# A change to a kernel

A Trainium2 kernel in raw Bass. Each change is traced through the code before it is run; then its result is given, and at the end why.

## The inputs

From the reference program:

~~~python
D_MODEL = 2048
BATCH = 1
SEQ = 256
DEPTH = 1
N_MEM = 256
BRANCH_W = 1024
N_BRANCH = 3
CHUNK = 128
SG_GROUPS = 8
SG_GROUP_W = BRANCH_W // SG_GROUPS
SSM_GROUP_W = 16
SSM_GROUPS = BRANCH_W // SSM_GROUP_W
SSM_STATE = 64
XA_HEADS = 4
XA_HEAD_DIM = BRANCH_W // XA_HEADS
N_IN = 7 * BRANCH_W + N_BRANCH * D_MODEL
EPS = 1e-6
DT_MIN = 1e-3
DT_MAX = 1e-1
EIG_CLIP = 1e-4
N_MIXERS = 2
GRID_W = 64
N_HEADS = 16
HEAD_DIM = D_MODEL // N_HEADS
WIN_H_MAX = 8
WIN_W = 16
CONV_WIDTH = 31
D_FF = 4 * D_MODEL
N_CONV_LAYERS = (DEPTH + N_MIXERS - 1) // N_MIXERS
N_NA_LAYERS = DEPTH // N_MIXERS
NORM_EPS = 1e-5
_drawn_inputs = setup_inputs
def setup_inputs(seed=0):
    out = dict(first_inputs(seed))
    for name, value in second_inputs(seed + 1).items():
        if name != "x":
            out[name + "_2"] = value
    return out
def setup_inputs(seed=0):
    import zlib
    import numpy as np
    out = dict(_drawn_inputs(seed))
    spreads = {}
    factors = {'mem_norm_g': 8.0,
     'sg_ln_g': 18.998,
     'sg_ln_b': 64.0,
     'ssm_a_re': 64.0,
     'ssm_a_im': 27.88,
     'ssm_log_dt': 28.112,
     'ssm_b_re': 38.296,
     'ssm_b_im': 38.296,
     'ssm_c_re': 37.992,
     'ssm_c_im': 38.536,
     'glu_w': 16.614,
     'glu_b': 64.0,
     'norm_mix_g_2': 6.061,
     'norm_ffn_g_2': 3.997,
     'final_norm_g_2': 7.809,
     'conv_b_pw1_2': 6.134,
     'conv_b_dw_2': 10.161,
     'conv_ln_g_2': 5.571,
     'conv_ln_b_2': 6.591,
     'conv_b_pw2_2': 4.078,
     'sg_b': 3.342}
    for name, (base, spread) in spreads.items():
        noise = np.random.default_rng([zlib.crc32(name.encode()), seed]).standard_normal(out[name].shape)
        drawn = base * np.exp(spread * noise) if base else spread * noise
        out[name] = __import__('jax').numpy.asarray(drawn.astype(out[name].dtype))
    for name, factor in factors.items():
        out[name] = (out[name] * factor).astype(out[name].dtype)
    return out
~~~

## The kernel

This version passes the check below. Parts that the changes do not touch are left out, as marked.

~~~python
import math
from contextlib import ExitStack
import numpy as np
import concourse.bass as bass
from concourse import mybir
F32 = mybir.dt.float32
F32R = mybir.dt.float32r
I32 = mybir.dt.int32
ALU = mybir.AluOpType
ACT = mybir.ActivationFunctionType
AX = mybir.AxisListType.X
T = 256
RAW, WN = 7, 4
# ... lines 14 to 26 left out
        self.banks, self.before, self.members = [], [], ()
        self.end = self.half = self.comb = self.evac = self.col = self.grp = 0
# ... lines 29 to 143 left out
STEP, JOBS = plan()
NC = len(STEP)
ENDED = {}
for _j in JOBS:
    if _j.kind != "G":
        ENDED.setdefault(_j.end, []).append(_j)
AT = {(j.stage, j.t): j for j in JOBS}
def end(stage, t):
    return AT[stage, t].end
def first(stage, t=0):
    return next(c for c in range(NC) if STEP[c][0] is AT[stage, t])
P1, P1_END = first("p1g"), end("cv", 15)
def ended(c, stage):
    return next((j for j in ENDED.get(c, ()) if j.stage == stage), None)
PLAIN = {c for c in range(NC) if STEP[c][0].kind == "C"}
ON_POOL = {c for c in range(4, 32, 2)} | (set(range(P1, P1_END + 12)) - set(range(P1_END, P1_END + 3)) -
                                             PLAIN)
LOW_V, LOW_G, HIGH = {}, {}, {}
for _c in range(NC):
# ... lines 163 to 171 stand in the diff
Q_ORDER = (3, 0, 1, 2)
LN_V, Z = 48, 55
ATT = 112
GELU, GELU_STEP = 168, 11
# ... lines 176 to 178 left out
    def wait_ge(self, sem, v):
        if self.seen.get(id(sem), 0) < v:
            self.e.wait_ge(sem, v)
            self.seen[id(sem)] = v
    def own(self):
        self.n += 1
        return 1
# ... lines 186 to 189 left out
def taps_plan():
    lanes, nxt, done, have, at, n_done = {}, 0, set(), 0, {}, 0
    def batch(c):
        nonlocal nxt, n_done
        n = 0
        while True:
# ... lines 196 to 231 left out
POST = end("out", 15)
HIGH_POST = range(POST + 3, POST + 11)
LN2 = P1_END
LAST_PAD = end("gt", 15)
HIGH_LN = range(LN2 + 4, LN2 + 10)
# ... lines 237 to 239 left out
def _build(nc, a, out, ctx):
    def sem(name):
        return ctx.enter_context(nc.semaphore(name))
# ... lines 243 to 265 left out
    Xf = tiles("Xf", o_X, 16)
    Mf = tiles("Mf", o_M, 16)
    cst = at("cst", o_C, NCONST)
    o = o_C + NCONST * 4
    ones = at("ones", o, 128)
# ... lines 271 to 277 left out
    uT = tiles("uT", o_F + 8 * K1, 8)
# ... lines 279 to 281 left out
    sq0 = tiles("sq0", o_YB, 16)
# ... lines 283 to 297 left out
    KT = tiles("KT", o_X + 8 * K1, 8)
# ... lines 299 to 310 left out
    dg = at("dg", o_F + 35 * K1, 512).rearrange("p (n t) -> p n t", n=4)
    unit = at("unit", o_F + 37 * K1, 128)
    bank = [ctx.enter_context(nc.psum_tensor(f"bank{i}", [128, 512], F32))[:, :] for i in range(8)]
    hp0 = HiLo(Yr[:, 0:32, :], 16)
    hp = HiLo(Hr, 16)
    mp = HiLo(Yr[:, 0:32, :], 16)
# ... lines 317 to 324 left out
    hid = HiLo(Yr[:, 0:32, :], 16)
    sums = small[:, 0:4].rearrange("p (c g) -> p c g", c=2)
    stat = small[:, 4:16]
# ... lines 328 to 333 stand in the diff
        return cst[:, off:off + 1]
    def cvs(name):
        off, width = C_OFF[name]
# ... lines 337 to 343 left out
    s_raw = [sem(f"s_raw{i}") for i in range(RAW)]
    s_cst0, s_cst, s_bc, s_sg, s_out = sem("s_cst0"), sem("s_cst"), sem("s_bc"), sem("s_sg"), sem("s_out")
    s_x = [sem(f"s_x{i}") for i in range(4)]
    s_mem = [sem(f"s_mem{i}") for i in range(4)]
    s_xa = [sem(f"s_xagain{i}") for i in range(4)]
    s_v, s_a, s_p = sem("s_v"), sem("s_a"), sem("s_p")
# ... lines 350 to 359 stand in the diff
                                               sem("s_cy"), sem("s_s5y"))
    s_gq, s_gpoly, s_gth, s_gy, s_gph, s_gpl = (sem("s_gq"), sem("s_gpoly"), sem("s_gth"), sem("s_gy"),
                                                sem("s_gph"), sem("s_gpl"))
# ... lines 363 to 385 left out
    def kept(j):
        return None if j.kind == "C" else {"au": scr[2 * j.t % 4], "ag": scr[(2 * j.t + 1) % 4], "g0": scr[j.t % 4], "xg": scr[j.t % 4],
                "g2": scr[j.t % 2], "b2": scr[2 + j.t % 2], "g1": Xf[:, j.t % 16, :], "glu": scr[j.t % 4],
                "bg": scr[j.t % 4], "b1": scr[j.t % 4], "bx": uT[:, j.t % 8, :], "q": qT[:, j.t % 8, :],
                "k": KT[:, j.t % 8, :], "b0": Mf[:, j.t % 16, :], "out": scrB[j.t % 2], "a": scrB[2 * j.t % 8],
                "gt": scrB[(2 * j.t + 1) % 8], "up": scrB[j.t % 8]}[j.stage]
    def done(w, j):
        if j.grp:
            w.wait_ge(s_grp, j.grp)
        else:
            w.wait_ge(s_mm, j.end)
# ... lines 397 to 400 left out
    def conv_done(w, ts):
        w.wait_ge(s_conv, sum(t <= max(ts) for t in ON_DVE))
        for t in ON_PE:
            if t in ts:
                w.wait_ge(s_evac, AT["cv", t].evac)
    def sync(e):
        w = Waits(e)
        def chunk(c):
            j, i = STEP[c]
            e.dma_start(raw[:, c % RAW, :], a[j.name][j.idx, i, :, :]).then_inc(s_raw[c % RAW], 16)
        def shift(t):
            i = ON_PE.index(t)
            w.wait_ge(s_pad, t + 1)
            e.dma_start(a["padded"][i, :, :], wide[i]).then_inc(s_away, 16)
            w.wait_ge(s_away, 16 * (i + 1))
            for r in range(4):
                e.dma_start(shifted[i][32 * r:32 * r + 32, :, :], a["padded"][i, :, :].rearrange(
# ... lines 418 to 432 stand in the diff
            if c + RAW - 1 < NC:
                w.wait_ge(s_mm, c)
                chunk(c + RAW - 1)
# ... lines 436 to 438 left out
            if c in (1, 3, 5, 7):
                i = c // 2
                e.dma_start(Mf[:, 4 * i:4 * i + 4, :], a["memT"][:, 4 * i:4 * i + 4, :]).then_inc(s_mem[i], 16)
# ... lines 442 to 449 left out
            if c >= OUT - 10 and (c - OUT + 10) % 4 == 0 and c < OUT + 6:
                i = (c - OUT + 10) // 4
                w.wait_ge(s_mg, 32 + 4 * i + 4)
                e.dma_start(Xf[:, 4 * i:4 * i + 4, :], a["xT"][:, 4 * i:4 * i + 4, :]).then_inc(s_xa[i], 16)
        for i in range(4):
            w.wait_ge(s_fin, i + 1)
            e.dma_start(out[:, 4 * i:4 * i + 4, :], Xf[:, 4 * i:4 * i + 4, :]).then_inc(s_out, 16)
        w.wait_ge(s_out, 64)
    def gpsimd(e):
        w = Waits(e)
        def low(c):
            if c not in ON_POOL:
                return
            w.wait_ge(s_hi, HIGH[c])
            if c >= P1 + 3:
                w.wait_ge(s_rstd, 4)
            if c >= P1_END + 3:
                w.wait_ge(s_wide, 3)
            e.tensor_tensor(wl[:, c % RAW, :], raw[:, c % RAW, :], wh[:, c % WN, :].bitcast(F32),
                            ALU.subtract).then_inc(s_low_g, 1)
# ... lines 470 to 490 left out
        e.affine_select(out=ident, in_=ident, compare_op=ALU.not_equal, fill=1.0, base=0, pattern=[[-1, 128]],
                        channel_multiplier=1).then_inc(s_id, 1)
        for c in range(1, NC):
            if c + 3 < NC:
                low(c + 3)
# ... lines 496 to 510 left out
    def scalar(e):
        w = Waits(e)
        def high(c):
            if c in PLAIN:
                return
            w.wait_ge(s_raw[c % RAW], 16 * (c // RAW + 1))
            if c >= WN:
                w.wait_ge(s_mm, c - WN + 1)
            e.activation(wh[:, c % WN, :], raw[:, c % RAW, :], ACT.Copy).then_inc(s_hi, 1)
# ... lines 520 to 525 stand in the diff
        def gated(j, n, pair, **kw):
            s = kept(j)
            w.wait_ge(s_comb, j.comb)
            e.activation(s, s, ACT.Silu).then_inc(s_sil, 1)
            w.wait_ge(s_gm, n + 1)
            e.activation(pair.hi[:, j.t, :], s, ACT.Copy, **kw).then_inc(s_gh, 1)
        def evac(j):
            t = j.t
# ... lines 534 to 540 stand in the diff
                w.wait_ge(s_ml, 8)
                for i in range(2):
# ... lines 543 to 548 stand in the diff
                w.wait_ge(s_z, 4)
                for i in range(2):
                    e.activation(Vn[:, i, t * 512:t * 512 + 512], bank[j.banks[i]], ACT.Copy).then_inc(s_evac, 1)
            elif j.stage == "au":
# ... lines 553 to 555 left out
            elif j.stage == "ag":
# ... lines 557 to 559 left out
                w.wait_ge(s_mm, end("v", 1))
                gated(j, t, ya)
            elif j.stage in ("g0", "g2", "g1"):
# ... lines 563 to 576 left out
                w.wait_ge(s_comb, j.comb)
                e.activation(kept(j), kept(j), ACT.Tanh, scale=0.5).then_inc(s_gate, 1)
            elif j.stage == "b0":
                w.wait_ge(s_gm, 8)
                half(j, Mf[:, t, :])
# ... lines 582 to 621 left out
            elif j.stage == "a":
                done(w, j)
                w.wait_ge(s_rstd, 4)
# ... lines 625 to 638 left out
            elif j.stage == "cv":
                w.wait_ge(s_mm, j.end)
# ... lines 641 to 643 left out
            elif j.stage == "p2":
                if t == 0:
                    e.preload_act_table(ACT.Sqrt)
                w.wait_ge(s_comb, j.comb)
                e.activation(h2.hi[:, t, :], Xf[:, t, :], ACT.Copy, scale=cv("ffn", t)).then_inc(s_h2h, 1)
                if t >= 8:
                    w.wait_ge(s_fqs, t - 7)
                e.activation(scrB[t % 8], Xf[:, t, :], ACT.Square).then_inc(s_fq, 1)
            elif j.stage == "up":
# ... lines 653 to 660 left out
                e.activation(hid.hi[:, t % 16, :], kept(j), ACT.Copy).then_inc(s_hidh, 1)
            elif j.stage == "dn" and t >= 48:
                w.wait_ge(s_comb, j.comb)
# ... lines 664 to 667 left out
                e.activation(scrB[t % 8], Xf[:, t - 48, :], ACT.Square).then_inc(s_oq, 1)
        def softmax(c):
# ... lines 670 to 676 left out
            elif i < 10 and i % 5 == 4:
                w.wait_ge(s_tr, n + 1)
                w.wait_ge(s_mm, end("v", 1))
                e.activation(pT[:, :, s * 128:s * 128 + 128], bank[7][:, 256:512].rearrange("p (m t) -> p m t", m=2),
                             ACT.Copy).then_inc(s_pt, 1)
            elif i >= 10:
                n = 2 * h + i - 10
                w.wait_ge(s_pv, n + 1)
                e.activation(qT[:, n, :], bank[7][:, 0:T], ACT.Copy).then_inc(s_o, 1)
        def norm_v(c):
# ... lines 687 to 698 left out
            elif c in (LN_V + 4, LN_V + 5):
                i = c - LN_V - 4
                w.wait_ge(s_vrstd, 2)
                e.activation(vn[:, i, :], vn[:, i, :], ACT.Copy, scale=stat[:, 4 * i + 2:4 * i + 3]).then_inc(s_vn, 1)
        def gelu(c):
            t, i = divmod(c - GELU, GELU_STEP)
            s = Pb[t % 2]
            if i == 0:
# ... lines 707 to 710 left out
                e.activation(s, uT[:, t, :], ACT.Square).then_inc(s_gq, 1)
            elif i == 2:
                w.wait_ge(s_gpoly, t + 1)
                e.activation(s, s, ACT.Tanh, scale=math.sqrt(2 / math.pi)).then_inc(s_gth, 1)
            elif i == 4:
                w.wait_ge(s_gy, t + 1)
                w.wait_ge(s_mm, end("b0", 15))
                e.activation(gp.hi[:, t, :], uT[:, t, :], ACT.Copy, scale=0.5).then_inc(s_gph, 1)
        def out_first(t):
            j = AT["out", t]
            w.wait_ge(s_comb, j.comb)
            if t >= 2:
                w.wait_ge(s_psum, t - 1)
            e.activation(scrB[2 + t % 2], kept(j), ACT.Square).then_inc(s_psq, 1)
            e.activation(F0[:, t, :], kept(j), ACT.Copy, scale=cv("post", t)).then_inc(s_f0, 1)
        def out_second(t):
# ... lines 727 to 729 left out
            e.activation(scrB[4 + t % 2], F0[:, t, :], ACT.Square).then_inc(s_fsq, 1)
        def post(c):
            j = AT["out", 15]
            w.wait_ge(s_comb, j.comb)
            w.wait_ge(s_psum, 14)
            e.activation(scrB[3], kept(j), ACT.Square).then_inc(s_psq, 1)
            w.wait_ge(s_fsum, 14)
            e.activation(scrB[5], kept(j), ACT.Square, scale=cv("post", 15)).then_inc(s_fsq, 1)
            root(3, st[:, 0:2])
            e.activation(F0[:, 15, :], kept(j), ACT.Copy, scale=cv("post", 15)).then_inc(s_f0, 1)
            root(4, st[:, 4:6])
            e.preload_act_table(ACT.Tanh)
            for t in range(16):
                w.wait_ge(s_mx, t + 1)
                w.wait_ge(s_mm, c)
                e.activation(h1.hi[:, t, :], slot(t), ACT.Copy).then_inc(s_h1h, 1)
                if t % 2 == 1:
                    high(c + 3 + t // 2)
        def conv_squares(n):
            t0, nt = CENTRED[n]
            w.wait_ge(s_ctr, n + 1)
            e.activation(F1[:, t0:t0 + nt, :], Mf[:, t0:t0 + nt, :], ACT.Square).then_inc(s_lsq, 1)
        def norm_conv():
            conv_squares(5)
            w.wait_ge(s_lneps, 1)
            e.activation(st[:, 10:12], st[:, 10:12], ACT.Sqrt).then_inc(s_lnroot, 1)
            e.preload_act_table(ACT.Silu)
            for n, (t0, nt) in enumerate(NORMED):
# ... lines 758 to 761 left out
                for t in range(t0, t0 + nt):
                    e.activation(val[:, t - t0, :], Mf[:, t, :], ACT.Silu, scale=cv("lng", t),
                                 bias=cv("lnb", t)).then_inc(s_lsil, 1)
                w.wait_ge(s_lsil, t0 + nt)
                e.activation(cp.hi[:, t0:t0 + nt, :], val, ACT.Copy).then_inc(s_cph, 1)
                if n >= 3:
                    high(LN2 + 1 + n)
        e.preload_act_table(ACT.Sqrt)
        for i in range(4):
            for t in range(4 * i, 4 * i + 4):
# ... lines 772 to 810 stand in the diff
                e.activation(tab[:, :, 1, :, :], ang.rearrange("p (s k n) -> p s k n", s=2, k=32),
                             ACT.Sin).then_inc(s_sin, 1)
                w.wait_ge(s_ang, 2)
# ... lines 814 to 822 left out
            if j is not None:
                t = j.t
                w.wait_ge(s_mg, 32 + t + 1)
                w.wait_ge(s_mm, end("glu", 7))
                e.activation(mgp.hi[:, t, :], Mf[:, t, :], ACT.Copy, scale=0.5).then_inc(s_mgh, 1)
# ... lines 828 to 831 left out
            if OUT + 8 <= c < OUT + 24:
# ... lines 833 to 836 left out
                e.activation(scrB[7], Xf[:, t, :], ACT.Square).then_inc(s_xsq, 1)
# ... lines 838 to 841 left out
            if c == PIVOT:
                w.wait_ge(s_piv, 1)
                e.activation(mA, bank[7][:, 0:T], ACT.Copy, scale=4.0).then_inc(s_mA, 1)
# ... lines 845 to 848 left out
            if c == FFN + 3:
                root(5, keep[1])
        root(6, keep[3])
    def vector(e):
        w = Waits(e)
        def low(c):
            if c in ON_POOL or c in PLAIN:
                return
# ... lines 857 to 869 stand in the diff
            w.wait_ge(s_root, n)
            e.reciprocal(dst, dst).then_inc(s_rstd, 1)
        def scaled(i, buf, gname, r, s_scaled, s_high, pair, s_low):
            if i < 8:
                e.scalar_tensor_tensor(buf[:, 2 * i, :], buf[:, 2 * i, :], cv(gname, 2 * i), r, ALU.mult, ALU.mult)
                e.scalar_tensor_tensor(buf[:, 2 * i + 1, :], buf[:, 2 * i + 1, :], cv(gname, 2 * i + 1), r, ALU.mult,
                                       ALU.mult).then_inc(s_scaled, 1)
            if i >= 2:
                u = 2 * i - 4
                w.wait_ge(s_high, i - 1)
                e.tensor_tensor(pair.lo[:, u:u + 2, :], buf[:, u:u + 2, :], pair.hi[:, u:u + 2, :].bitcast(F32),
                                ALU.subtract).then_inc(s_low, 1)
# ... lines 882 to 887 stand in the diff
            e.tensor_tensor(s, s, other, ALU.mult).then_inc(s_gm, 1)
            w.wait_ge(s_gh, n + 1)
            w.wait_ge(s_gm, n + 1)
            if scale is None:
                e.tensor_tensor(pair.lo[:, j.t, :], s, pair.hi[:, j.t, :].bitcast(F32), ALU.subtract).then_inc(s_gl, 1)
            else:
                e.scalar_tensor_tensor(pair.lo[:, j.t, :], s, scale, pair.hi[:, j.t, :].bitcast(F32), ALU.mult,
                                       ALU.subtract).then_inc(s_gl, 1)
        def evac(j):
# ... lines 897 to 909 stand in the diff
                add_half(j, kept(j))
                w.wait_ge(s_comb, j.comb)
                w.wait_ge(s_z, 4)
# ... lines 913 to 919 left out
            elif j.stage == "b0":
                add_half(j, Mf[:, t, :])
                w.wait_ge(s_comb, j.comb)
                w.wait_ge(s_gate, t + 1)
                e.scalar_tensor_tensor(Mf[:, t, :], kept(AT["g0", t]), 1.0, Mf[:, t, :], ALU.add,
                                       ALU.mult).then_inc(s_mg, 1)
            elif j.stage in ("b2", "b1"):
                n = (16 if j.stage == "b2" else 32) + t + 1
                gate = kept(AT["g2" if j.stage == "b2" else "g1", t])
                add_half(j, kept(j))
                w.wait_ge(s_comb, j.comb)
# ... lines 931 to 934 left out
                e.tensor_tensor(Mf[:, t, :], Mf[:, t, :], kept(j), ALU.add).then_inc(s_mg, 1)
# ... lines 936 to 940 left out
            elif j.stage == "glu":
                add_half(j, kept(j))
                w.wait_ge(s_comb, j.comb)
# ... lines 944 to 946 left out
                e.scalar_tensor_tensor(uT[:, t, :], kept(j), 1.0, uT[:, t, :], ALU.add, ALU.mult).then_inc(s_glu, 1)
# ... lines 948 to 953 left out
            elif j.stage == "gt":
                if t == 0:
                    e.tensor_scalar(hb, cvs("bpw1")[:, 16:32], 0.5, None, ALU.mult).then_inc(s_hb, 1)
                taps(("before", j.end))
                if t < 15:
                    w.wait_ge(s_evac, j.evac)
                if t in ON_PE:
                    w.wait_ge(s_zero, ON_PE.index(t) + 1)
# ... lines 962 to 969 left out
                if t == 15:
# ... lines 971 to 975 left out
                    e.tensor_tensor(fold[0], fold[0], Mf[:, 8:12, :], ALU.add).then_inc(s_fold, 1)
# ... lines 977 to 989 left out
            elif j.stage == "p2":
# ... lines 991 to 994 left out
                e.tensor_tensor(Xf[:, t, :], Xf[:, t, :], bk[:, T:2 * T], ALU.add).then_inc(s_comb, 1)
                w.wait_ge(s_h2h, t + 1)
                w.wait_ge(s_comb, j.comb)
# ... lines 998 to 1005 left out
            elif j.stage == "up":
                s = kept(j)
                add_half(j, s)
                w.wait_ge(s_comb, j.comb)
                w.wait_ge(s_rstd, 5)
# ... lines 1011 to 1151 left out
        def s5_main(c):
# ... lines 1153 to 1180 left out
            elif i == 4:
# ... lines 1182 to 1187 left out
                st = states(tt, q)
# ... lines 1189 to 1241 left out
        def spatial(c):
            i, half_step = divmod(c - Z, 2)
            if half_step == 1:
# ... lines 1245 to 1247 left out
                for g in (2 * i, 2 * i + 1):
                    o = 256 * (g % 2)
                    ins = e.scalar_tensor_tensor(zb[:, g, :].rearrange("p (c t) -> p c t", c=2),
# ... lines 1251 to 1292 left out
        def across(v, n, s_done):
            e.tensor_tensor(dg[:, n:n + 2, :], ident[:, None, :].broadcast_to((128, 2, 128)),
                            v[:, :, None].broadcast_to((128, 2, 128)), ALU.mult).then_inc(s_done, 1)
        def post(c):
# ... lines 1297 to 1320 left out
            e.tensor_scalar(r2, a, 0.0, 1e-5, ALU.max, ALU.add).then_inc(s_eps, 1)
# ... lines 1322 to 1326 left out
            def x1(t):
                w.wait_ge(s_v, w.n)
                e.tensor_tensor(Xf[:, t, :], Xf[:, t, :], half6, ALU.add).then_inc(s_v, w.own())
            w.wait_ge(s_root, 4)
            e.reciprocal(r2, r2).then_inc(s_rstd, 1)
            w.wait_ge(s_rstd, 4)
# ... lines 1333 to 1379 left out
        def norm_conv():
# ... lines 1381 to 1384 left out
            e.tensor_scalar(st[:, 14:18], bank[7][:, 0:4], 1.0, None, ALU.mult).then_inc(s_v, w.own())
# ... lines 1386 to 1390 left out
            e.reciprocal(rs, rs).then_inc(s_v, w.own())
# ... lines 1392 to 1394 left out
            e.tensor_tensor(dg, ident[:, None, :].broadcast_to((128, 4, 128)),
                            st[:, 10:14][:, :, None].broadcast_to((128, 4, 128)), ALU.mult).then_inc(s_dg, 1)
            def times(n):
                t0, nt = NORMED[n]
                f = Mf[:, t0:t0 + nt, :]
# ... lines 1400 to 1411 left out
            for n, (t0, nt) in enumerate(NORMED):
                f = Mf[:, t0:t0 + nt, :]
# ... lines 1414 to 1421 left out
        e.memset(ones, 1.0 / 2048).then_inc(s_ones, 1)
        for i in range(4):
            for t in range(4 * i, 4 * i + 4):
# ... lines 1425 to 1452 stand in the diff
            if S5_SET <= c <= S5_SIN:
                next(main_setup, None)
                if c == S5_SIN:
                    for _ in main_setup:
                        pass
            if S5_SIN < c < S5:
                next(main_scales, None)
# ... lines 1460 to 1474 left out
            if j is not None:
# ... lines 1476 to 1478 left out
                e.scalar_tensor_tensor(mgp.lo[:, t, :], Mf[:, t, :], 0.5, mgp.hi[:, t, :].bitcast(F32), ALU.mult,
# ... lines 1480 to 1501 left out
            if c == NEXT + 2:
                w.wait_ge(s_ctr, 2)
                w.wait_ge(s_mx, 16)
                e.tensor_tensor(fold[0], Mf[:, 0:4, :], Mf[:, 4:8, :], ALU.add).then_inc(s_fold, 1)
# ... lines 1506 to 1510 left out
            if c == FFN + 3:
                rstd(5, keep[1], 1e-5)
        rstd(6, keep[3], 1e-5)
        w.wait_ge(s_rstd, 6)
        for i in range(4):
            for t in range(4 * i, 4 * i + 4):
                ins = e.scalar_tensor_tensor(Xf[:, t, :], Xf[:, t, :], cv("fin", t), keep[3], ALU.mult, ALU.mult)
# ... lines 1518 to 1524 stand in the diff
                "out": (mgp, s_mgl, 1, 0), "p1g": (h1, s_h1l, 1, 0), "a": (h1, s_h1l, 1, 0), "gt": (h1, s_h1l, 1, 0), "p2g": (cp, s_cpl, 0, 0),
                "p2": (cp, s_cpl, 0, 0),
                "up": (h2, s_h2l, 1, 0), "dn": (hid, s_hidl, 1, 0)}
        def ready(per, k):
            return k // per + 1 if per else NORMED_FOR[k]
        def chunk(c):
            j, i = STEP[c]
            pair, s_act, per, n0 = ACTS.get(j.stage, (None,) * 4)
            n0 = j.t // 16 * 16 if j.stage == "dn" else n0
            if i == 0:
                for before in j.before:
                    if before is not None and before.kind == "W":
                        w.wait_ge(s_comb, before.comb)
# ... lines 1538 to 1546 left out
            s, r = c % WN, c % RAW
            first_part, last_part = i == 0, i == j.nch - 1
            if j.kind == "G":
                ins = chunk_for_all(j, i, s, r, pair, s_act, per)
            elif j.kind == "M":
                for kk in range(2):
# ... lines 1553 to 1556 left out
                    for h in range(2):
                        xh = pair.hi[:, k, h * 128:h * 128 + 128]
                        xl = pair.lo[:, k, h * 128:h * 128 + 128]
                        dst = bank[j.banks[h]]
                        e.matmul(dst, xh, rh, start=first_part and kk == 0, stop=False)
                        e.matmul(dst, xh, rl, start=False, stop=False)
                        ins = e.matmul(dst, xl, rh, start=False, stop=last_part and kk == 1)
            else:
                dst = bank[j.banks[0]]
                for kk in range(8):
# ... lines 1567 to 1570 left out
                    if j.kind == "W":
                        e.matmul(dst.rearrange("p (h t) -> p h t", h=2), lh, pair.both[:, :, k, :],
                                 start=first_part and kk == 0, stop=last_part and kk == 7, skip_group_check=True)
                        ins = e.matmul(dst[:, 0:T], ll, pair.hi[:, k, :], start=False, stop=last_part and kk == 7,
                                       skip_group_check=True)
                    else:
                        e.matmul(dst[:, 0:T], lh, pair.hi[:, k, :], start=first_part and kk == 0, stop=False)
                        e.matmul(dst[:, 0:T], lh, pair.lo[:, k, :], start=False, stop=False)
                        ins = e.matmul(dst[:, 0:T], ll, pair.hi[:, k, :], start=False, stop=last_part and kk == 7)
            ins.then_inc(s_mm, 1)
        def chunk_for_all(lead, i, s, r, pair, s_act, per):
            n = len(lead.members)
            for kk in range(lead.kpc):
                k = lead.kpc * i + kk
                w.wait_ge(s_act, ready(per, k))
                for m, j in enumerate(lead.members):
                    if k == 0:
                        for before in j.before:
                            if before is not None and before.kind == "W":
                                w.wait_ge(s_comb, before.comb)
# ... lines 1591 to 1595 left out
                    if j.kind == "W":
# ... lines 1597 to 1599 left out
                        ins = e.matmul(both[:, 0:T], ll, pair.hi[:, k, :], start=False, stop=z, skip_group_check=True)
                        if z and j.tells:
                            ins.then_inc(s_grp, 1)
# ... lines 1603 to 1605 left out
                    ins = e.matmul(of(j), ll, pair.hi[:, k, :], start=False, stop=z, skip_group_check=True)
                    if z and j.tells:
                        ins.then_inc(s_grp, 1)
            return ins
        def stats(src, col, first_part=False):
            for h in range(2):
                ins = e.matmul(bank[7][:, col + h:col + h + 1], src[:, h * 128:h * 128 + 128], ones[:, 0:1],
                               start=first_part and h == 0, stop=False, skip_group_check=True)
            return ins
# ... lines 1615 to 1620 stand in the diff
            w.wait_ge(s_evac, AT["v", 1].evac)
            w.wait_ge(s_m, 4 * tt)
            w.wait_ge(s_s5y, tt - 1)
            for r in range(2):
                for q in range(4):
                    ins = e.matmul(bank[S5_BANK[q]][:, r * T:(r + 1) * T], Bs[32 * q:32 * q + 32, r, tt, :],
                                   uT[32 * q:32 * q + 32, tt, :], start=True, stop=True)
            ins.then_inc(s_bu, 1)
        def cy(tt):
# ... lines 1630 to 1632 left out
            for r in range(2):
                for q in range(4):
                    ins = e.matmul(bank[6][32 * q:32 * q + 32, 0:T], Cs[:, r, 4 * tt + q, :], states(tt, q)[:, r, :],
                                   start=r == 0, stop=r == 1)
            ins.then_inc(s_cy, 1)
        def softmax(c):
            h, i = divmod(c - ATT, 12)
            n, s = 2 * h + i // 5, i // 5
            if i < 10 and i % 5 == 0:
                w.wait_ge(s_comb, AT["k", 7].comb)
# ... lines 1643 to 1646 left out
                for d in range(2):
                    ins = e.matmul(bank[7][:, 0:T], qT[:, 2 * h + d, s * 128:s * 128 + 128], KT[:, 2 * h + d, :],
                                   start=d == 0, stop=d == 1)
                ins.then_inc(s_sc, 1)
            elif i < 10 and i % 5 == 4:
                w.wait_ge(s_soft, n + 1)
                w.wait_ge(s_id, 1)
                for m in range(2):
                    ins = e.transpose(bank[7][:, 256 + m * 128:256 + m * 128 + 128], Pb[s][:, m * 128:m * 128 + 128],
                                      ident)
                ins.then_inc(s_tr, 1)
            elif i >= 10:
                n = 2 * h + i - 10
                w.wait_ge(s_evac, AT["v", 1].evac)
                w.wait_ge(s_pt, 2 * h + 2)
                w.wait_ge(s_o, n)
                for m in range(2):
                    ins = e.matmul(bank[7][:, 0:T], Vn[:, m, n * 128:n * 128 + 128], pT[:, m, :], start=m == 0,
                                   stop=m == 1)
                ins.then_inc(s_pv, 1)
        def taps(c, j):
            w.wait_ge(s_raw[c % RAW], 16 * (c // RAW + 1))
            w.wait_ge(s_shift[j.idx % 3], 64 * (j.idx // 3 + 1))
            for m in range(8):
                for g in range(4):
                    n = 32 * (8 * g + m)
                    ins = e.matmul(bank[j.banks[0]][32 * g:32 * g + 32, 0:T], raw[:, c % RAW, n:n + 32],
                                   shifted[j.idx][:, g, 4 * m:4 * m + T], start=m == 0, stop=m == 7)
            ins.then_inc(s_mm, 1)
        def sum_of(bk, src, ts, first_part=False, last_part=False):
            for t in ts:
                ins = e.matmul(bank[bk][:, 0:T], ones, src[:, t, :], start=first_part and t == ts[0],
                               stop=last_part and t == ts[-1])
            return ins
        def sums_conv():
            w.wait_ge(s_mA, 1)
            w.wait_ge(s_ctr, 4)
            stats(Mf[:, 12, :], 0, first_part=True)
            w.wait_ge(s_lsq, 4)
            stats(F1[:, 12, :], 2)
            w.wait_ge(s_fold, 4)
            for t in range(2):
                stats(fold[0][:, t, :], 0)
        def norm_conv():
            w.wait_ge(s_fold, 6)
            for t in range(2):
                stats(fold[1][:, t, :], 2)
            w.wait_ge(s_ctr, 5)
            for t in (13, 14):
                stats(Mf[:, t, :], 0)
            w.wait_ge(s_lsq, 5)
            for t in (13, 14):
                stats(F1[:, t, :], 2)
            w.wait_ge(s_ctr, 6)
            stats(Mf[:, 15, :], 0)
            w.wait_ge(s_lsq, 6)
            stats(F1[:, 15, :], 2).then_inc(s_lnm, 1)
# ... lines 1704 to 1720 stand in the diff
            if Z <= c < Z + 8 and (c - Z) % 2 == 0:
                i = (c - Z) // 2
                w.wait_ge(s_vn, 2)
# ... lines 1724 to 1726 left out
                for g in (2 * i, 2 * i + 1):
                    for h in range(2):
                        o = 256 * (g % 2) + 128 * h
                        ins = e.matmul(bank[7][:, o:o + 128], vn[:, h, g * 128:g * 128 + 128], sgw[:, g, :], start=True,
                                       stop=True)
                ins.then_inc(s_zmm, 1)
# ... lines 1733 to 1742 left out
            if c == POST:
                w.wait_ge(s_xsum, 16)
                stats(extra[1], 6, first_part=True)
                w.wait_ge(s_psum, 15)
                stats(keep[0], 0)
                w.wait_ge(s_xf15, 1)
                stats(Mf[:, 0, :], 4)
                w.wait_ge(s_psq, 16)
                stats(scrB[3], 0).then_inc(s_mean, 1)
                w.wait_ge(s_fsq, 16)
                stats(scrB[5], 2)
                w.wait_ge(s_xfp, 15)
                stats(keep[2], 4)
                w.wait_ge(s_fsum, 15)
                stats(extra[0], 2).then_inc(s_mean, 1)
# ... lines 1758 to 1760 left out
                e.matmul(bank[6][:, 0:T], unit, dg[:, 0:2, :], start=True, stop=True).then_inc(s_wide, 1)
                w.wait_ge(s_eps, 4)
                w.wait_ge(s_dg, 2)
                e.matmul(bank[7][:, T:2 * T], unit, dg[:, 2:4, :], start=True, stop=True).then_inc(s_wide, 1)
            if c == PIVOT:
                conv_done(w, range(4))
                w.wait_ge(s_eps, 4)
                sum_of(7, Mf, range(4), first_part=True, last_part=True).then_inc(s_piv, 1)
# ... lines 1769 to 1777 left out
        w.wait_ge(s_eps, 5)
# ... lines 1779 to 1867 left out
~~~

## The check

Each version is built for the chip and then run in the instruction-level simulator with its race detector on. The run must end, and the outputs must be finite and agree with the reference within bounds. A version can fail by a data race, a semaphore race, a deadlock, NaN or inf, wrong values, a read of memory that it has not written, or a refusal by the build. The simulator fills memory that was never written with NaN and refuses most reads of bytes that still belong to an earlier tile.

## Change 1, to the kernel above

~~~diff
--- before.py
+++ after.py
@@ -163,9 +163,10 @@
     HIGH[_c] = HIGH.get(_c - 1, 0) + (_c not in PLAIN)
     LOW_V[_c] = LOW_V.get(_c - 1, 0) + (_c not in ON_POOL and _c not in PLAIN)
     LOW_G[_c] = LOW_G.get(_c - 1, 0) + (_c in ON_POOL)
-RX = 5
-MEM_SQ, MEM_R = 17, 23
-MEM_N = 26
+RX = 7
+X_N = (8, 9, 10, 11, 12, 13, 15, 17, 19, 21)
+MEM_SQ, MEM_R = 17, 24
+MEM_N = 32
 S5_SET, S5_SIN, S5_STEP = 50, 67, 5
 BIAS = 36
 S5 = 81
@@ -328,6 +329,7 @@
     hb = small[:, 16:32]
     r_mem, r_x = Pb
     st = small[:, 32:64]
+    rs_x, rs_mem = st[:, 0:2], st[:, 2:4]
     mA = keep[0]
     def cv(name, i=0):
         off = C_OFF[name][0] + i
@@ -350,10 +352,11 @@
     s_hi, s_low_v, s_low_g, s_mm = sem("s_hi"), sem("s_low_v"), sem("s_low_g"), sem("s_mm")
     s_half, s_comb, s_evac = sem("s_half"), sem("s_comb"), sem("s_evac")
     s_sum, s_mean, s_eps, s_root, s_rstd = sem("s_sum"), sem("s_mean"), sem("s_eps"), sem("s_root"), sem("s_rstd")
+    s_xdg, s_rb = sem("s_xdg"), sem("s_rb")
     s_ones, s_id = sem("s_ones"), sem("s_id")
     s_x0h, s_x0l, s_xq = sem("s_x0h"), sem("s_x0l"), sem("s_xq")
     s_xn, s_hh, s_hl = sem("s_xn"), sem("s_hh"), sem("s_hl")
-    s_mq, s_mn, s_mh, s_ml = sem("s_mq"), sem("s_mn"), sem("s_mh"), sem("s_ml")
+    s_mn, s_mh, s_ml = sem("s_mn"), sem("s_mh"), sem("s_ml")
     s_u = sem("s_u")
     s_ang, s_sin, s_s5 = sem("s_ang"), sem("s_sin"), sem("s_s5")
     s_tab, s_bu, s_m, s_n, s_n4, s_cy, s_s5y = (sem("s_tab"), sem("s_bu"), sem("s_m"), sem("s_n"), sem("s_n4"),
@@ -418,15 +421,16 @@
                     "(g c) x -> c g x", g=4)[:, :, r:r + 284]).then_inc(s_shift[i % 3], 16)
         e.dma_start(cst[:, 0:16], a["cst"][:, 0:16]).then_inc(s_cst0, 16)
         e.dma_start(Xf[:, 0:4, :], a["xT"][:, 0:4, :]).then_inc(s_x[0], 16)
+        chunk(0)
         e.dma_start(Xf[:, 4:8, :], a["xT"][:, 4:8, :]).then_inc(s_x[1], 16)
-        chunk(0)
         chunk(1)
+        chunk(2)
         e.dma_start(Xf[:, 8:12, :], a["xT"][:, 8:12, :]).then_inc(s_x[2], 16)
-        chunk(2)
+        chunk(3)
         e.dma_start(Xf[:, 12:16, :], a["xT"][:, 12:16, :]).then_inc(s_x[3], 16)
+        for c in range(4, RAW):
+            chunk(c)
         e.dma_start(cst[:, 16:NCONST], a["cst"][:, 16:NCONST]).then_inc(s_cst, 16)
-        for c in range(3, RAW):
-            chunk(c)
         for c in range(1, NC + 1):
             if c == LAST_PAD:
                 shift(15)
@@ -520,6 +524,9 @@
         def root(n, dst):
             w.wait_ge(s_eps, n)
             e.activation(dst, dst, ACT.Sqrt).then_inc(s_root, 1)
+        def norm_across(n, dst):
+            w.wait_ge(s_rb, n)
+            e.activation(dst, bank[7][:, 0:T], ACT.Copy, scale=2048.0).then_inc(s_rstd, 1)
         def half(j, dst, **kw):
             w.wait_ge(s_mm, j.end)
             e.activation(dst, bank[j.banks[0]][:, T:2 * T], ACT.Copy, **kw).then_inc(s_half, 1)
@@ -534,7 +541,7 @@
             if j.stage == "bx":
                 half(j, uT[:, t, :])
             elif j.stage == "q":
-                w.wait_ge(s_hl, 8)
+                w.wait_ge(s_hl, 4)
                 half(j, qT[:, t, :], scale=1.0 / 16)
             elif j.stage == "av":
                 w.wait_ge(s_mm, j.end)
@@ -543,6 +550,7 @@
                     e.activation(vn[:, i, t * 512:t * 512 + 512], bank[j.banks[i]], ACT.Copy,
                                  accum_out=sums[:, i, t:t + 1]).then_inc(s_evac, 1)
             elif j.stage == "k":
+                w.wait_ge(s_hl, 8)
                 half(j, KT[:, t, :])
             elif j.stage == "v":
                 w.wait_ge(s_mm, j.end)
@@ -772,39 +780,42 @@
                 w.wait_ge(s_cst0, 16)
                 w.wait_ge(s_x[i], 16)
                 e.activation(hp0.hi[:, t, :], Xf[:, t, :], ACT.Copy, scale=cv("pre", t)).then_inc(s_x0h, 1)
-            if i < 3:
-                high(i)
-        for i in range(4):
-            e.activation(sq0[:, 4 * i:4 * i + 4, :], Xf[:, 4 * i:4 * i + 4, :], ACT.Square).then_inc(s_xq, 1)
-            if i == 1:
-                high(3)
-        w.wait_ge(s_cst, 16)
+            for c in ((0,), (1, 2), (3, 4), ())[i]:
+                high(c)
         for c in range(1, NC + 1):
-            if c == RX:
-                root(1, r_x)
+            if c in (1, 2):
+                for i in (2 * c - 2, 2 * c - 1):
+                    e.activation(sq0[:, 4 * i:4 * i + 4, :], Xf[:, 4 * i:4 * i + 4, :], ACT.Square).then_inc(s_xq, 1)
             if c in (end("gt", 1), LAST_PAD):
                 for j in ENDED[c]:
                     evac(j)
-            if c + 3 < NC and c + 3 not in HIGH_POST and c + 3 not in HIGH_LN:
+            if 4 < c + 3 < NC and c + 3 not in HIGH_POST and c + 3 not in HIGH_LN:
                 high(c + 3)
             if c not in (end("gt", 1), LAST_PAD):
                 for j in ENDED.get(c, ()):
                     evac(j)
-            if RX + 2 <= c < RX + 10:
-                u = 2 * (c - RX - 2)
+            if c == RX:
+                w.wait_ge(s_cst, 16)
+                norm_across(1, r_x)
+            if c == RX - 1:
+                root(1, rs_x)
+            if c - 1 in X_N[0:8]:
+                u = 2 * X_N.index(c - 1)
                 w.wait_ge(s_xn, u // 2 + 1)
                 e.activation(hp.hi[:, u:u + 2, :], Xf[:, u:u + 2, :], ACT.Copy).then_inc(s_hh, 1)
             if MEM_SQ <= c < MEM_SQ + 4:
                 i = c - MEM_SQ
                 w.wait_ge(s_mem[i], 16)
-                w.wait_ge(s_rstd, 1)
-                e.activation(sq0[:, 4 * i:4 * i + 4, :], Mf[:, 4 * i:4 * i + 4, :], ACT.Square).then_inc(s_mq, 1)
+                w.wait_ge(s_mean, 1)
+                e.activation(sq0[:, 4 * i:4 * i + 4, :], Mf[:, 4 * i:4 * i + 4, :], ACT.Square).then_inc(s_xq, 1)
+            if c == MEM_R - 1:
+                root(2, rs_mem)
             if c == MEM_R:
-                root(2, r_mem)
+                norm_across(2, r_mem)
             if MEM_N + 1 <= c < MEM_N + 9:
                 u = 2 * (c - MEM_N - 1)
                 w.wait_ge(s_mn, u // 2 + 1)
-                w.wait_ge(s_mm, end("bx", 7))
+                w.wait_ge(s_mm, end("q", 7))
                 e.activation(mp.hi[:, u:u + 2, :], Mf[:, u:u + 2, :], ACT.Copy).then_inc(s_mh, 1)
             if c == S5_SIN:
                 w.wait_ge(s_ang, 1)
@@ -857,13 +868,20 @@
             w.wait_ge(s_hi, HIGH[c])
             e.tensor_tensor(wl[:, c % RAW, :], raw[:, c % RAW, :], wh[:, c % WN, :].bitcast(F32),
                             ALU.subtract).then_inc(s_low_v, 1)
-        def tree():
-            n = 16
-            while n > 2:
-                n //= 2
-                e.tensor_tensor(sq0[:, 0:n, :], sq0[:, 0:n, :], sq0[:, n:2 * n, :], ALU.add).then_inc(s_v, w.own())
-                w.wait_ge(s_v, w.n)
-            e.tensor_tensor(sq0[:, 0:1, :], sq0[:, 0:1, :], sq0[:, 1:2, :], ALU.add).then_inc(s_sum, 1)
+        def squares_folded(n):
+            w.wait_ge(s_xq, 4 * n)
+            e.tensor_tensor(sq0[:, 0:8, :], sq0[:, 0:8, :], sq0[:, 8:16, :], ALU.add).then_inc(s_v, w.own())
+            yield
+            w.wait_ge(s_v, w.n)
+            e.tensor_tensor(sq0[:, 0:4, :], sq0[:, 0:4, :], sq0[:, 4:8, :], ALU.add).then_inc(s_sum, 1)
+        def norm_rows(n, v):
+            w.wait_ge(s_mean, n)
+            e.tensor_scalar(v, bank[7][:, 0:2], 1e-6, None, ALU.add).then_inc(s_eps, 1)
+            w.wait_ge(s_root, n)
+            e.reciprocal(v, v).then_inc(s_v, w.own())
+            w.wait_ge(s_v, w.n)
+            w.wait_ge(s_id, 1)
+            across(v, 0, s_xdg)
         def rstd(n, dst, eps):
             w.wait_ge(s_mean, n)
             e.tensor_scalar(dst, bank[7][:, 0:T], eps, None, ALU.add).then_inc(s_eps, 1)
@@ -882,6 +900,10 @@
         def add_half(j, dst):
             w.wait_ge(s_half, j.half)
             e.tensor_tensor(dst, dst, bank[j.banks[0]][:, 0:T], ALU.add).then_inc(s_comb, 1)
+        def times_norm(j):
+            w.wait_ge(s_comb, j.comb)
+            w.wait_ge(s_rstd, 1)
+            e.tensor_tensor(kept(j), kept(j), r_x, ALU.mult).then_inc(s_u, 1)
         def gated(j, n, other, pair, scale=None):
             s = kept(j)
             w.wait_ge(s_sil, n + 1)
@@ -897,13 +919,13 @@
             t, bk = j.t, bank[j.banks[0]]
             if j.stage == "bx":
                 add_half(j, uT[:, t, :])
-                w.wait_ge(s_comb, j.comb)
-                w.wait_ge(s_rstd, 1)
-                e.tensor_tensor(uT[:, t, :], uT[:, t, :], r_x, ALU.mult).then_inc(s_u, 1)
+                if j.end > RX:
+                    times_norm(j)
             elif j.stage == "q":
                 w.wait_ge(s_half, j.half)
                 e.scalar_tensor_tensor(qT[:, t, :], bk[:, 0:T], 1.0 / 16, qT[:, t, :], ALU.mult,
                                        ALU.add).then_inc(s_comb, 1)
+                times_norm(j)
             elif j.stage == "k":
                 add_half(j, KT[:, t, :])
             elif j.stage == "au":
@@ -1425,28 +1447,32 @@
                 w.wait_ge(s_x0h, t + 1)
                 e.scalar_tensor_tensor(hp0.lo[:, t, :], Xf[:, t, :], cv("pre", t), hp0.hi[:, t, :].bitcast(F32),
                                        ALU.mult, ALU.subtract).then_inc(s_x0l, 1)
-            if i < 3:
-                low(i)
-        low(3)
-        w.wait_ge(s_xq, 4)
-        tree()
-        w.wait_ge(s_cst, 16)
+            for c in ((0,), (1, 2), (3,), ())[i]:
+                low(c)
+        x_folded, mem_folded = squares_folded(1), squares_folded(2)
         main_setup, main_scales = s5_setup(), s5_scales()
         for c in range(1, NC + 1):
             if c + 3 < NC and c not in (POST, LAST_PAD):
                 low(c + 3)
-            if c == RX:
-                rstd(1, r_x, 1e-6)
+            if c in (RX - 4, RX - 3):
+                next(x_folded, None)
             for j in ENDED.get(c, ()):
                 evac(j)
-            if RX < c <= RX + 10:
+            if c == RX - 1:
+                norm_rows(1, rs_x)
+            if c == RX:
+                w.wait_ge(s_cst, 16)
+            if c == RX + 1:
+                for t in range(8):
+                    if AT["bx", t].end <= RX:
+                        times_norm(AT["bx", t])
+            if c in X_N:
                 w.wait_ge(s_rstd, 1)
-                scaled(c - RX - 1, Xf, "pre", r_x, s_xn, s_hh, hp, s_hl)
-            if c == MEM_SQ + 4:
-                w.wait_ge(s_mq, 4)
-                tree()
-            if c == MEM_R:
-                rstd(2, r_mem, 1e-6)
+                scaled(X_N.index(c), Xf, "pre", r_x, s_xn, s_hh, hp, s_hl)
+            if c in (MEM_SQ + 4, MEM_SQ + 5):
+                next(mem_folded, None)
+            if c == MEM_R - 1:
+                norm_rows(2, rs_mem)
             if MEM_N <= c < MEM_N + 10:
                 w.wait_ge(s_rstd, 2)
                 scaled(c - MEM_N, Mf, "memg", r_mem, s_mn, s_mh, mp, s_ml)
@@ -1518,7 +1544,7 @@
             ins.then_inc(s_fin, 1)
     def tensor(e):
         w = Waits(e)
-        ACTS = {"bx": (hp0, s_x0l, 1, 0), "q": (hp, s_hl, 2, 0), "av": (hp, s_hl, 2, 0), "k": (mp, s_ml, 2, 0),
+        ACTS = {"bx": (hp0, s_x0l, 1, 0), "q": (hp0, s_x0l, 1, 0), "av": (hp, s_hl, 2, 0), "k": (mp, s_ml, 2, 0),
                 "v": (mp, s_ml, 2, 0), "au": (hp, s_hl, 2, 0), "ag": (hp, s_hl, 2, 0), "g0": (hp, s_hl, 2, 0),
                 "b0": (ya, s_gl, 1, 0), "xg": (hp, s_hl, 2, 0), "g2": (hp, s_hl, 2, 0), "b2": (yx, s_gl, 1, 8),
                 "g1": (hp, s_hl, 2, 0), "glu": (gp, s_gpl, 1, 0), "bg": (hp, s_hl, 2, 0), "b1": (yb, s_gl, 1, 16),
@@ -1615,6 +1641,16 @@
         def mean(src):
             w.wait_ge(s_ones, 1)
             e.matmul(bank[7][:, 0:T], ones, src, start=True, stop=True).then_inc(s_mean, 1)
+        def mean_squares(n):
+            w.wait_ge(s_ones, 1)
+            w.wait_ge(s_sum, n)
+            w.wait_ge(s_rstd, n - 1)
+            for t in range(4):
+                ins = stats(sq0[:, t, :], 0, first_part=t == 0)
+            ins.then_inc(s_mean, 1)
+        def norm_across(n):
+            w.wait_ge(s_xdg, n)
+            e.matmul(bank[7][:, 0:T], ones, dg[:, 0:2, :], start=True, stop=True).then_inc(s_rb, 1)
         def bu(tt):
             w.wait_ge(s_u, tt + 1)
             w.wait_ge(s_bc, 64)
@@ -1704,17 +1740,14 @@
             w.wait_ge(s_dg, 3)
             e.matmul(bank[6], unit, dg, start=True, stop=True).then_inc(s_wide, 1)
         for c in range(NC):
-            if c == RX:
-                w.wait_ge(s_sum, 1)
-                mean(sq0[:, 0, :])
-            if c == MEM_R:
-                w.wait_ge(s_sum, 2)
-                w.wait_ge(s_eps, 1)
-                mean(sq0[:, 0, :])
+            if c in (RX - 1, MEM_R - 1):
+                mean_squares(1 if c == RX - 1 else 2)
+            if c in (RX, MEM_R):
+                norm_across(1 if c == RX else 2)
             if c in (BIAS + 1, BIAS + 3):
                 h = (c - BIAS) // 2
                 w.wait_ge(s_tril, 1)
-                w.wait_ge(s_eps, 2)
+                w.wait_ge(s_rstd, 2)
                 if h == 1:
                     w.wait_ge(s_bias, 4)
                 e.matmul(bank[7], ones, sgw[:, 4 * h:4 * h + 4, :], start=True, stop=True).then_inc(s_wsum, 1)
~~~

### Trace

1. The diff in order:
 - Constants: RX 5→7, X_N added, MEM_R 23→24, MEM_N 26→32.
 - `rs_x`, `rs_mem` in `small`; semaphores s_xdg and s_rb added, s_mq removed.
 - Sync: preload DMAs reordered; the rest of `cst` comes last.
 - Scalar: `norm_across`; q evac waits s_hl 4, k evac s_hl 8; `high` order, squares, roots, s_hh and s_mh loops moved; mp.hi waits for end("q",7).
 - Vector: `squares_folded`, `norm_rows`, `times_norm`, deferred bx scaling, X_N schedule.
 - Tensor: q reads hp0; `mean_squares` and `norm_across` on bank 7; the BIAS wait becomes s_rstd 2.

2. Chunk positions. A raw chunk feeds eight 128-wide k-tiles in kind W, or two 512-wide ones in kind M. With K = 16 tiles, a W job takes 2 chunks and an M job 8. The eight bx jobs end by 16 and the eight q jobs at 18, …, 32. The two av jobs (`vn[:, i, t * 512:...]`, t = 0, 1) take 16 chunks. `plan` is left out, but the constants fix the order: LN_V = 48 normalises vn, the Z = 55 matmuls wait for s_vn, and `bu` from S5 = 81 waits for the evac of v 1. Sixteen chunks each for bx, q, av, k and v fit: av ends at 40 and 48, k at 64, v at 80.

3. Does the prelude hang at `high(4)`? It waits s_mm 1. Chunk 0 reads hp0 tiles 0..7 and low(0). Vector makes these in trips i = 0 and 1, which need only scalar work before `high(4)`. Chunks 0..6 are loaded with no wait. `4 < c + 3` skips only the repeat of high(4). This closes.

4. Does anything read late `cst` columns too early? Scalar and vector wait s_cst 16 at c = 7. Before that only cv("pre") is printed, with s_cst0 waited for. The first `scaled` is at c = 8. No fault here.

5. X statistics. Squares are at scalar c = 1, 2 (s_xq 4). Vector folds 16→8 at c = 3 and 8→4 at c = 4 (s_sum 1). Tensor runs `mean_squares(1)` before chunk 6. Its first matmul starts the group and clears the bank's bits, so column 1 is overwritten first and then added to, as the Trainium skill's PSUM page states. Vector adds eps (s_eps 1), scalar takes the root at c = 6, vector forms the reciprocal and waits s_v, then writes dg. Tensor, before chunk 7, waits s_xdg 1. Ones of 1/2048 times diagonal dg gives v/2048, and scale 2048 restores it. Scalar's copy raises s_rstd 1. Each link waits on work no later than its own trip, and none of that work stands behind the wait of a later link, so there is no cycle. What else lies at dg's bytes this early is in left-out lines.

6. Is bank 7 rewritten too soon? `mean_squares(2)` waits s_rstd 1, after scalar's read; BIAS waits s_rstd 2. The `norm_across` matmul comes after vector's read, through s_xdg. sq0 is refilled at c = 17 only after s_mean 1. All are ordered.

7. Deferred scaling. At c = 8 the evac of bx 3 raises s_u before bx 0, 1 and 2 do, so `bu(0)`'s s_u ≥ 1 alone does not name tile 0. By chunk 81, however, tensor has waited on much later vector increments, such as s_comb for k and v banks. The Trainium skill gives VectorE a strict FIFO queue, so tile 0's multiply lies behind them. q raises s_u after all eight bx, which disturbs no printed wait.

8. Does q write over live Xf? KT starts at o_X + 8 K1, and the waits suggest qT covers Xf 0..7; its line is left out. s_hl 4 is raised by i = 5 (u = 6), the last low over tiles 6 and 7, at c = 13. The first q evac is at 18. KT waits s_hl 8, raised at c = 21. hp0 stays intact for q because mp.hi waits for s_mm 32. q is scaled by r_x afterwards, so the value agrees.

9. Memory statistics. Squares at 17..20, folds at 21 and 22, `mean_squares(2)` before chunk 23, root at 23, `norm_across(2)` at 24. This is the same shape as step 5, with s_xq 8 and s_sum 2. No cycle.

10. Memory scaling. Vector runs `scaled(c - MEM_N, ...)` for c = 32..41. s_ml rises from i = 2, each time after `w.wait_ge(s_high, i - 1)`. First: i = 2, c = 34, needs s_mh 1. Middle: i = 5, c = 37, needs s_mh 4. Last: i = 9, c = 41, needs s_mh 8 and raises s_ml to 8. Scalar raises s_mh at c = 33..40: first u = 0 at 33, last u = 14 at 40. These lines stand after the `evac(j)` loop of the same trip.

11. Who waits for s_ml before k? The scalar evac branch `elif j.stage == "av":` has `w.wait_ge(s_mm, j.end)` followed by the unchanged `w.wait_ge(s_ml, 8)`. Could it run before s_mh 8? av 0 ends at 40, so in trip c = 40 scalar does high(43), then evac(av 0), and blocks on s_ml 8 with s_mh at 7. s_ml 8 needs vector's last low, which waits for s_mh 8. That increment is the scalar activation with u = 14, later in this same trip, behind the blocked wait. Vector stops with s_ml at 7 and tensor soon lacks high chunks.

12. Does the former schedule show the same cycle? With MEM_N = 26 scalar finished s_mh at c = 34 and vector s_ml at 35, five trips before 40. The shift by six moves the last s_mh to trip 40, just behind the evac. If k instead came at chunk 32, that chunk would need s_ml 4 from vector c = 37, whose low(40) needs s_mm 37: also a cycle.

13. Weighing: the statistics, bank 7 reuse and q scaling are ordered by printed waits. The wait in step 11 cannot be met under any timing, since an engine waits for its own later instruction. The forecast is a hang around chunk 40, before any output; the only reservation is the left-out job order, which the constants fix closely.

Verdict before the run: it deadlocks (chance of passing: 6 in 100).

### Result

The version deadlocked.

~~~text
DeadlockException: Deadlock detected!
simulate(): machine quiescent with 69 timeline(s) still parked — deadlock:
  core 0 I-11444: parked on SemWait { wait: SyncWait { sync_type: semaphore, id: 128, ant_name: Some("s_low_v"), wait_mode: sem_ge_imm, wait_value: Some(31), wait_reg: None }, receive_overhead_ns: 29 }
  core 0 I-11462
~~~

## Trying a fix

Step 11 found it. Fourteen of chunks 0 to 44 are in `ON_POOL`, so `s_low_v` 31 is chunk 44's low part, due in trip 41 behind scalar's blocked `s_ml` 8 wait in trip 40. `MEM_N = 32` set this off; that wait likely guards live bytes, so the schedule must move earlier.

~~~diff
--- before.py
+++ after.py
@@ -167,5 +167,5 @@
 X_N = (8, 9, 10, 11, 12, 13, 15, 17, 19, 21)
 MEM_SQ, MEM_R = 17, 24
-MEM_N = 32
+MEM_N = 30
 S5_SET, S5_SIN, S5_STEP = 50, 67, 5
 BIAS = 36
~~~

Scalar raises the eighth `s_mh` in trip 38 and vector the eighth `s_ml` in trip 39, both before the evac of av 0 in trip 40. The first mp.hi copy, in trip 31, waits for `s_mm` 32; chunks 30 and 31 already have their high and low parts issued, so this closes. Risks left are the overlay at dg's bytes, left-out bias work that now shares trips with the scaling, and a race that the hang hid. Chance of passing: 77 in 100.

The patched version passed the check.

The pass confirms that `MEM_N = 30` removes the hang in the simulator; the patched version was not run on a chip. It cures the fault: every wait stays, and vector's last `scaled` falls in trip 39. What it gives up is room: scalar's first mp.hi copy, in trip 31, now waits for `s_mm` 32, a chunk beyond its trip. That the `s_ml` wait guards live bytes was a guess at left-out lines, and no run tested it.

## Why change 1 failed

ScalarE cannot pass a wait that can be met only after its own later instruction. The rule comes from in-order issue: the position in the program counts, and trip 40 puts the evac first. Before the change `MEM_N = 26` gave scalar trip 34 and vector trip 35, well ahead of it.

A chip would hang too (not run): no timing can meet the wait, and the Trainium skill's debugging page lists unsatisfiable semaphore waits as a cause of hangs.

The trace in hindsight. The forecast was right, and step 11 decided it. Step 2 inferred the job order, since `plan` is left out; the message, whose printed part shows only the `s_low_v` 31 wait, agrees with it, and so does the pass of the patched version.

Vector's first obstacle is `low(44)`, which waits for s_hi 45; the s_mh 8 wait of step 11 lies behind it in the same trip. So moving the activations ahead of the evac within trip 40 would not be enough. The patched version keeps the new statistics, the bank 7 reuse and the q scaling, so its pass clears the doubts of steps 5 to 9 in the simulator only.

To carry over. When a schedule constant moves a producer to later trips of an in-order engine, list every wait in that engine's earlier or same-trip code whose chain leads back to the moved instruction. Compare the last producing trip with the first such wait, including the order within the trip, and check that no engine in between needs later work of the waiting engine before it reaches its link of the chain.
